# A change to a kernel

A Trainium2 kernel in raw Bass. Each change is traced through the code before it is run; then its result is given, and at the end why.

## The inputs

From the reference program:

~~~python
D_MODEL = 1024
BATCH = 1
SEQ = 256
DEPTH = 2
HEAD_DIM = 64
BRANCH_WIDTH = 512
N_BRANCH = 4
SSM_HEADS = 8
SSM_HEAD_DIM = 64
SSM_INNER = SSM_HEADS * SSM_HEAD_DIM
SSM_GROUPS = 2
SSM_STATE = 128
SSM_CONV = 4
SSM_CHUNK = 256
SSM_CONV_CH = SSM_INNER + 2 * SSM_GROUPS * SSM_STATE
FOX_HEADS = 8
MOBA_HEADS = 8
MOBA_BLOCK = 256
MOBA_TOPK = 3
MOBA_Q_BLOCK = 64
DSA_HEADS = 8
IDX_HEADS = 4
IDX_DIM = 64
DSA_TOPK = 256
Q_BLOCK = 128
ROPE_THETA = 10000.0
FFN_HIDDEN = -(-8 * D_MODEL // (3 * 256)) * 256
EPS = 1e-6
IN_SPLITS = (
    SSM_INNER, SSM_INNER, SSM_GROUPS * SSM_STATE, SSM_GROUPS * SSM_STATE, SSM_HEADS,
    FOX_HEADS * HEAD_DIM, FOX_HEADS * HEAD_DIM, FOX_HEADS * HEAD_DIM, FOX_HEADS,
    MOBA_HEADS * HEAD_DIM, MOBA_HEADS * HEAD_DIM, MOBA_HEADS * HEAD_DIM,
    DSA_HEADS * HEAD_DIM, DSA_HEADS * HEAD_DIM, DSA_HEADS * HEAD_DIM,
    IDX_HEADS * IDX_DIM, IDX_DIM, IDX_HEADS,
)
D_IN = sum(IN_SPLITS)
CTX_LEN = 256
GRID_W = 64
A_HEADS = 4
def setup_inputs(seed=0):
    out = dict(first_inputs(seed))
    for name, value in second_inputs(seed + 1).items():
        if name != "x":
            out[name + "_2"] = value
    return out
def setup_inputs(seed=0):
    import zlib
    import numpy as np
    out = dict(_drawn_inputs(seed))
    spreads = {}
    factors = {'b_gate': 4.639,
     'norm1_g_2': 3.804,
     'ln_v_g_2': 6.679,
     'ln_v_b_2': 8.0,
     'b_s_2': 8.0,
     'q_norm_g_2': 8.0,
     'k_norm_g_2': 8.0,
     'lam_q1_2': 3.173,
     'lam_k1_2': 197.168,
     'lam_q2_2': 6.094,
     'lam_k2_2': 189.168,
     'subln_g_2': 5.692,
     'conv_b_2': 8.0,
     'ln_c_g_2': 8.0,
     'ln_c_b_2': 37.693,
     'ffn_conv_b_2': 8.0,
     'norm2_g_2': 3.944}
    for name, (base, spread) in spreads.items():
        noise = np.random.default_rng([zlib.crc32(name.encode()), seed]).standard_normal(out[name].shape)
        drawn = base * np.exp(spread * noise) if base else spread * noise
        out[name] = jnp.asarray(drawn.astype(out[name].dtype))
    for name, factor in factors.items():
        out[name] = (out[name] * factor).astype(out[name].dtype)
    return out
~~~

## The kernel

This version passes the check below. Parts that the changes do not touch are left out, as marked.

~~~python
import math
from contextlib import ExitStack
import numpy as np
import concourse.bass as bass
from concourse import mybir
ALU = mybir.AluOpType
ACT = mybir.ActivationFunctionType
F32 = mybir.dt.float32
F32R = mybir.dt.float32r
AX_X = mybir.AxisListType.X
P = 128
D = 1024
KD = D // P
SEQ = 256
DEPTH = 2
EPS = 1e-6
NEG = -1e30
NW = 512
HD = 64
HEADS = 8
BW = HEADS * HD
C_Z, C_XBC, C_DT = 0, 512, 1536
C_FOX, C_FF = 1544, 3080
C_MOBA, C_DSA = 3088, 4624
C_IQ, C_IK, C_IW = 6160, 6416, 6480
D_IN = 6484
XBC = 1024
TAPS = 4
IDX_HEADS = 4
KEEP = 64
FFN = 2816
KF = FFN // P
BRANCHES = 4
A_W, B_W, C_W = 256, 512, 256
B_HEADS, B_V, B_QK = 4, 128, 64
C_Q, C_K, C_V, C_C = 512, 1024, 1536, 2048
IN_COLS = 2560
C_CONV = 31
PADC = C_CONV // 2
MODS = 6
RING_W, RING_S, AHEAD = 4, 4, 3
OPERAND_AT, OPERAND_STEP = 384, 512
SLAB_K = 2
FREE_BANKS = (4, 5, 6, 7)
def widths(n):
    return [(a, min(NW, n - a)) for a in range(0, n, NW)]
class Step:
    def __init__(self, kind, n=None, gain=None, x=None, sums0=None, out0=None, used=None, src=None, col=None,
                 waits=None, dst=None, kt=None, bank=None, hi=None, blocks=None, s=None, weight=None, layer=None, row=None,
                 w=None, act=None, tiles=None, banks=None, first=None, last=None, c=None, a=None, evac=None, turned=None,
                 ready=None, l=None, bank_t=None, xs=None, h=None, q=None, sums=None, ybanks=None, heads=None, g=None, br=None,
# ... lines 52 to 54 left out
        self.kind = kind
        self.n, self.gain, self.x, self.sums0, self.out0, self.used, self.src, self.col, self.waits = n, gain, x, sums0, out0, used, src, col, waits
        self.dst, self.kt, self.bank, self.hi, self.blocks, self.s, self.weight, self.layer, self.row = dst, kt, bank, hi, blocks, s, weight, layer, row
        self.w, self.act, self.tiles, self.banks, self.first, self.last, self.c, self.a, self.evac = w, act, tiles, banks, first, last, c, a, evac
        self.turned, self.ready, self.l, self.bank_t, self.xs, self.h, self.q, self.sums, self.ybanks = turned, ready, l, bank_t, xs, h, q, sums, ybanks
        self.heads, self.g, self.br, self.j, self.vcol, self.qt, self.mix, self.x0, self.f = heads, g, br, j, vcol, qt, mix, x0, f
        self.war, self.silu, self.mc, self.gate, self.i, self.k, self.lo, self.halves, self.sq0 = war, silu, mc, gate, i, k, lo, halves, sq0
        self.ssq0, self.t, self.k0, self.sq, self.n0, self.pool, self.split, self.d = ssq0, t, k0, sq, n0, pool, split, d
        self.parts, self.rest, self.rounds = parts, rest, []
        self.after = list(after)
class Planner:
    def __init__(self):
        self.steps = []
        self.uses = [0] * 8
        self.count = {}
        self.gemm_banks = 0
        self.turns = (0, 1, 2, 3)
        self.free = FREE_BANKS
        self.slabs = []
        self.first_slab, self.x_start = {}, {}
        self.dense = []
        self.mod_queue, self.mod_every, self.mod_since, self.mod_bank = [], 0, 0, 0
        self.mod_reads, self.mod_last = [], []
    def bank(self, b):
        k = self.uses[b]
        self.uses[b] += 1
        return (b, k)
    def misc(self):
        return self.bank(self.free[self.tick("free_turn") % len(self.free)])
    def gemm_bank(self):
        self.gemm_banks += 1
        return self.bank(self.turns[(self.gemm_banks - 1) % len(self.turns)])
    def gemm_turn(self):
        self.gemm_banks += 1
        return self.turns[(self.gemm_banks - 1) % len(self.turns)]
    def next_bank(self):
        return self.turns[self.gemm_banks % len(self.turns)]
    def tick(self, name, n=1):
        self.count[name] = self.count.get(name, 0) + n
        return self.count[name]
    def now(self, name):
        return self.count.get(name, 0)
    def add(self, kind, **k):
        st = Step(kind=kind, **k)
        self.steps.append(st)
        return st
def warm(pl, n):
    return Step(kind="warm", n=n, waits=[("psum_free7", pl.uses[7])])
def drained(*banks):
    return [(f"psum_free{b}", k + 1) for b, k in banks]
def interleave(a, b):
    out, i = [], 0
    for n, s in enumerate(a):
        out.append(s)
        while i < len(b) and (i + 1) * len(a) <= (n + 1) * len(b):
            out.append(b[i])
            i += 1
    return out + b[i:]
def weave(slabs, others):
    out, i = [], 0
    for at, st in others:
        while i < min(at, len(slabs)):
            out.append(slabs[i])
            i += 1
        out.append(st)
    return out + slabs[i:]
def riding(slabs, att, splits):
    heads = [n for n, st in enumerate(att) if st.kind == "attn_v"]
    return (slabs[:1] + att[:1] + slabs[1:2] + interleave(slabs[2:-3], att[1:heads[-1]]) + slabs[-3:-2] + att[heads[-1]:]
            + slabs[-2:-1] + splits + slabs[-1:])
def gemm(pl, weight, layer, act, tiles, nk, col0, width, evac, row0=0, kt0=0, ready=(), turned=False, order=None, parts=None, early=0, late=0,
         **more):
    steps = []
    order = order or range(0, nk, SLAB_K)
    hasdict = isinstance(ready, dict)
    held = []
    for c, (a, w) in enumerate(widths(width)):
        banks = []
        for _ in range(w // P if turned else tiles):
            banks.append(pl.gemm_bank())
        for at, k in enumerate(order):
            n = min(SLAB_K, nk - k)
            last = at == len(order) - 1
            st = Step(kind="slab", s=len(pl.slabs), weight=weight, layer=layer, row=row0 + k, n=n, col=col0 + a, w=w,
                      act=act, kt=kt0 + k, tiles=tiles, banks=banks, first=at == 0, last=last, c=c, a=a, evac=evac,
                      turned=turned, **more)
            st.ready = []
            if c == 0 and hasdict:
                st.ready = [w for i in range(n) for w in ready.get(k + i, [])]
            elif c == 0 and at == 0:
                st.ready = list(ready)
            if c == 0 and at < early or a + w == width and at >= len(order) - late:
                st.parts = parts
                held.append(Step(kind="slab_rest", rest=st))
                if isinstance(ready, list) and c == 0:
                    st.ready, held[-1].ready = ([w for i in range(n) for w in half.get(k + i, [])] for half in ready)
            elif isinstance(ready, list) and c == 0 and early:
                st.ready = [w for half in ready for i in range(n) for w in half.get(k + i, [])]
            b, use = banks[-1]
            st.used = (f"psum_full{b}", use + 1) if last else ("slab_used", pl.tick("slab_used"))
            pl.slabs.append(st)
            st.d = len(pl.dense)
            pl.dense.append(st)
            steps.append(st)
            if held and (last or c == 0 and at == early - 1):
                steps += held
                held = []
            if pl.mod_every:
                pl.mod_since += 1
                if pl.mod_queue and pl.mod_since % pl.mod_every == 0:
                    st.after = mod_ride(pl, pl.mod_bank)
                elif pl.mod_since % pl.mod_every == pl.mod_gap:
                    st.after = mod_reader(pl, pl.mod_bank)
            elif (pl.mod_queue or pl.mod_last) and tiles == 2 and st.s >= 3 * RING_W:
                if pl.mod_queue and at % 4 == 0 and at + 3 < len(order):
                    st.after = mod_ride(pl, pl.next_bank())
                elif at % 4 == 2:
                    st.after = mod_reader(pl, pl.next_bank())
    return steps
MOD_COLS = list(range(0, 2 * KD)) + list(range(3 * KD, 5 * KD))
MOD_GATES = (list(range(2 * KD, 3 * KD)), list(range(5 * KD, 6 * KD)))
def mod_ride(pl, bank):
    l, c = pl.mod_queue.pop(0)
    n = len(pl.mod_reads) + len(pl.mod_last)
    st = Step(kind="slab", s=len(pl.slabs), weight="w_mod_2", layer=l, c=c, evac="mod", mc=n, banks=[pl.bank(bank)],
              first=True, last=True, war=pl.mod_reads[n - 2] if n >= 2 else [])
    b, use = st.banks[0]
    st.used = (f"psum_full{b}", use + 1)
    pl.slabs.append(st)
    pl.mod_last.append(st)
    return [st]
def mod_reader(pl, bank):
    if not pl.mod_last:
        return []
    st = pl.mod_last.pop(0)
    l, c, part = st.layer, st.c, st.c // KD
    bk = pl.bank(bank)
    pl.mod_reads.append([(f"psum_full{bk[0]}", bk[1] + 1)])
    if part in (2, 5):
        return [Step(kind="mod_gate", l=l, c=c, mc=st.mc, gate=part // 3, j=c % KD, waits=drained(*st.banks), banks=[bk])]
    steps = [Step(kind="mod_cols", l=l, c=c, mc=st.mc, waits=drained(*st.banks), banks=[bk])]
    if part in (1, 4) and c % KD == KD - 1:
        steps.append(Step(kind="mod_gain", l=l, i=part // 3, waits=drained(bk)))
    return steps
def plan_first(pl):
    pl.mod_queue = [(i, c) for i in range(DEPTH) for c in MOD_COLS]
    for l in range(DEPTH):
        def split(src, col, waits, dst, kt, blocks=2):
            bk = pl.misc()
            return Step(kind="split", src=src, col=col, waits=list(waits), dst=dst, kt=kt, bank=bk,
                        hi=pl.tick("split_hi"), blocks=blocks)
        def split_ready(ss):
            return {s.kt + i: drained(s.bank) for s in ss for i in range(s.blocks)}
        def norm(g):
            n = pl.tick("norms")
            x0 = pl.now("x_new")
            if n > 1:
                pl.steps.append(warm(pl, 14))
            ss = [split("x", 256 * i, [("x_new", x0 - 2 + 2 * (i // 2))], "act", 2 * i) for i in range(4)]
            for st in ss:
                st.gain = g
            pl.steps += ss
            pl.add("norm", n=n, x=x0)
            return n, split_ready(ss)
        def postnorm(g, out):
            n = pl.now("postnorms")
            pl.tick("postnorms")
            for st in out:
                st.g = n
            st = pl.add("postnorm", n=n, gain=g, x0=pl.now("x_new"), mix=drained(*out[-1].banks))
            pl.tick("x_new", 4)
        nm, ready = norm(2 * l)
# ... lines 227 to 229 left out
        def u_upto(col):
            return drained(*u[((col - 1) // NW) * per].banks)
        def branch_splits(n, waits):
            return [split("y", 256 * g, waits, "y%d" % (n % 2), 2 * g) for g in range(2)]
# ... lines 234 to 268 left out
        def head_out(steps):
            return drained(*[s.bank for s in steps if s.kind == "attn_v"][-2:])
        def gates(n, j):
            g = pl.now("gates")
            pl.tick("gates")
            return gemm(pl, "w_gate", l, "act", 2, KD, n * D + j * NW, NW, "gate", g=g, br=n, j=j, i=nm,
                        war=[("merged", merged.get(g - 2, 0))])
        def proj(n, j, ready):
            g = base_gate + 2 * n + j
            ps = gemm(pl, "w_branch", l, "y%d" % (n % 2), 2, BW // P, j * NW, NW, "proj", row0=n * (BW // P),
                      ready=ready, g=g, br=n, j=j)
            if n:
                merged[g] = pl.tick("merged", 2)
            return ps
# ... lines 283 to 302 left out
        for st in moba:
# ... lines 304 to 316 left out
        for st in pl.slabs[first:]:
# ... lines 318 to 324 left out
        nm, ready = norm(2 * l + 1)
        hidden, waiting, ups = [], [], {}
        pl.last_ffn, pl.x_ffn = len(pl.slabs), pl.now("x_new")
# ... lines 328 to 342 left out
            hidden += waiting
        out = gemm(pl, "w_ffn_out", l, "hid", 2, KF, 0, D, "mix", ready=split_ready(hidden))
        pl.steps += weave(out, [(3, st) for st in waiting])
        pl.last_out = out
        postnorm(2 * l + 1, out)
def plan_second(pl):
    assert not pl.mod_queue and not pl.mod_last
    pl.mod_bank, pl.mod_gap, pl.turns = 7, 2, (0, 1, 2, 3)
    def ending(root, splits):
        last = pl.steps.pop()
        pl.steps += [root, last] + splits[:2] + [Step(kind="res_rest", rest=last.rest)]
        return []
    for l in range(DEPTH):
        T = 4 if l == 0 else 2
        pl.x_start[l] = pl.now("x_new")
        def norm(i, tiles, sums, first=False, each=False):
            n = pl.tick("roots2")
            root = Step(kind="norm2", n=n, tiles=tiles, x=pl.now("x_new"), sums=sums, first=first)
            out = pl.tick("xn_out", len(tiles))
            ss = [Step(kind="modsplit", l=l, i=i, k=k, tiles=tiles, bank=pl.misc(), waits=[("xn_out", out)], lo=pl.tick("mod_lo"),
                       q=pl.tick("mod_half"), last=each or k in (2, KD - 2)) for k in range(0, KD, 2)]
            return root, ss, {st.k + i: [("mod_lo", st.lo)] for st in ss for i in range(2)}
        def between(ss):
            return [(0, st) for st in ss[:4]] + [(1, st) for st in ss[4:6]] + [(2, st) for st in ss[6:]]
        lat, ctx = [0, 1], [2, 3]
        now = pl.now("norm2_sums")
        if l == 0:
            end = pl.steps.pop()
            at = pl.steps.index(pl.last_out[10])
            root, c, of_ctx = norm(0, ctx, pl.tick("norm2_sums", 4), each=True)
            pl.steps[at:at] = [Step(kind="ctx_sums", n=now)]
            at = pl.steps.index(pl.last_out[14])
            pl.steps[at:at] = [root]
            root, a, of_lat = norm(0, lat, pl.tick("norm2_sums", 4), first=True)
            pl.steps += c[:2] + [end]
            ss = [(1, c[2]), (1, c[3]), (2, root), (3, a[0]), (3, a[1]), (4, a[2]), (5, a[3])]
            ready = [of_ctx, of_lat]
        else:
            root, a, ready = norm(0, lat, now - 2)
            ss = ending(root, a)
            root, b, of_ctx = norm(0, ctx, now)
            ss += [(1, a[2]), (2, a[3]), (2, root), (4, b[0]), (4, b[1]), (5, b[2]), (6, b[3])]
        pl.first_slab[l] = len(pl.slabs)
        def project(col, tiles, ready=(), **more):
            return gemm(pl, "w_in_2", l, "act2", tiles, KD, col, NW, "p", ready=ready, **more)
        def landed(*products):
            return drained(*[b for g in products for b in g[-1].banks])
        gq = project(C_Q, T, ready, parts=[ctx, lat], early=3 if l == 0 else 0)
        gc = project(C_C, T)
        gk = project(C_K, 4, of_ctx if l else ())
        moved = len(gq) - KD // SLAB_K
        ga = project(0, T)
        gv = project(C_V, 4)
        cglu = Step(kind="cglu", l=l, tiles=T, waits=landed(gc))
        ct = Step(kind="cT", l=l, tiles=T, banks=[pl.misc(), pl.misc()])
        taps = [PADC] + [k for k in range(C_CONV) if k != PADC]
        wide = [Step(kind="c_taps", l=l, tiles=T, banks=ct.banks, n=taps[i:i + 4], last=i + 4 >= C_CONV)
                for i in range(0, C_CONV, 4)]
        slow = [Step(kind="c_taps_slow", l=l, tiles=T, banks=ct.banks, n=taps[i:i + 3]) for i in range(0, C_CONV, 3)]
        qk = []
        for i, (g, tiles, at) in enumerate(((gq, T, 4), (gk, 4, 12))):
            more = dict(l=l, i=i, tiles=tiles, waits=landed(g), sq0=pl.now("qk_sq"))
            pl.tick("qk_sq", tiles)
# ... lines 406 to 409 left out
        def ln(col, g, waits):
            n = pl.tick("lns")
            more = dict(l=l, tiles=T, col=col, g=g, n=n, sq=pl.tick("ln_sq", T), waits=waits)
            return Step(kind="ln", **more), Step(kind="ln_scale", **more)
# ... lines 414 to 425 left out
        pl.turns = (0, 1)
# ... lines 427 to 454 left out
        pl.mod_queue = [(l, c) for c in MOD_GATES[0]]
# ... lines 456 to 470 left out
        pl.turns = (0, 1, 2, 3)
        order = [0, 1, 6, 7, 2, 3, 4, 5]
        cols = [0, P] + [C_Q + P * i for i in range(4)] + [C_C, C_C + P]
        done = {0: drained(*agate.banks), 6: [("csilu_out", l + 1)], 2: [("subln_out", subs[-1].n)]}
        ss = [Step(kind="ysplit", l=l, k=k, col=cols[k], tiles=T, bank=pl.misc(), waits=done.get(k, []),
                   hi=pl.tick("split2_hi")) for k in order]
        def residual(weight, act, nk, g, ready, summed, others=(), order=None):
            out = gemm(pl, weight, l, act, T, nk, 0, D, "res", ready=ready, g=g, order=order, parts=[lat, ctx],
                       late=3 if T == 4 else 0)
            for st in out:
                if st.last:
                    st.x0, st.sums, st.l = pl.now("x_new"), pl.now("norm2_sums"), summed
                    pl.tick("x_new", T)
                    if summed:
                        pl.tick("norm2_sums", T)
            pl.steps += weave(out, others)
        residual("w_out_2", "act2", KD, 0, {st.k: drained(st.bank) for st in ss}, True, between(ss), order[::SLAB_K])
        now = pl.now("norm2_sums")
        if T == 4:
            root, a, ready = norm(1, lat, now - 2)
            ss = ending(root, a)
            root, b, of_ctx = norm(1, ctx, now)
            ready = [ready, of_ctx]
            ss += [(1, a[2]), (2, a[3]), (2, root), (3, b[0]), (3, b[1]), (4, b[2]), (5, b[3])]
        else:
            hot = warm(pl, 24)
            root, a, ready = norm(1, lat, now)
            pl.steps += [root, hot]
            ss = [(0, a[0]), (0, a[1]), (1, a[2]), (2, a[3])]
        pl.mod_queue, pl.mod_every, pl.mod_since = [(l, c) for c in MOD_GATES[1]], 5, 0
        base = pl.now("hid_lo")
        pl.turns, pl.gemm_banks = tuple(range(7)), 0
        for c, (a, w) in enumerate(widths(FFN)):
            n0 = pl.now("hid_lo")
            for weight, evac in (("w_gate_2", "ffg"), ("w_val_2", "ffv")):
                pl.steps += weave(gemm(pl, weight, l, "act2", T, KD, a, w, evac, ready=ready, turned=True, n0=n0,
                                       parts=[lat, ctx], early=3 if T == 4 and c == 0 and weight == "w_gate_2" else 0), ss)
                ready = ss = ()
            pl.tick("hid_lo", w // P)
        assert not pl.mod_queue and not pl.mod_last
        pl.mod_every = 0
        pl.turns = (0, 1, 2, 3)
        residual("w_down_2", "hid2", KF, 1, {k: [("hid_lo", base + k + 1)] for k in range(KF)}, l == 0)
ROWS2 = 1536
COLS2 = 48 + 16 + 4 + 64 + 88
SUB_EXP = 10
CONSTS, PARAMS = 8, 3 + DEPTH
LAM_INIT = [0.8 - 0.6 * math.exp(-0.3 * l) for l in range(DEPTH)]
ROWS = 2 * HEADS + 2 * HEADS + BW
def build(nc, A, out, second=True):
    pl = Planner()
# ... lines 522 to 524 left out
    pl.steps = [one for st in pl.steps for one in [st] + st.after]
    slabs, dense = pl.slabs, pl.dense
    for st in dense:
        name = "slab_split_pool" if st.pool else "slab_split"
        st.split = (name, pl.tick(name))
    used, waiting = -1, []
    for st in pl.steps:
        if st.kind == "slab":
            waiting.append(st.s + AHEAD)
        if st.kind in ("slab", "slab_rest"):
            while waiting and (waiting[0] >= len(slabs) or slabs[waiting[0]].evac == "mod" or slabs[waiting[0]].d - RING_S <= used):
                st.rounds.append(waiting.pop(0))
            of = st.rest or st
            if of.evac != "mod" and (st.rest or not st.parts):
                used = of.d
    with ExitStack() as ctx:
        def sb(name, shape, dt=F32, stack=ctx):
            return stack.enter_context(nc.sbuf_tensor(name, shape, dt))
        sems = {}
        def sem(name):
            if name not in sems:
                sems[name] = ctx.enter_context(nc.semaphore(name))
            return sems[name]
        def need(eng, waits):
            for name, value in waits:
                if value > 0:
                    eng.wait_ge(sem(name), value)
        def fill(eng, bank):
            need(eng, [(f"psum_free{bank[0]}", bank[1])])
        def filled(eng, bank):
            need(eng, [(f"psum_full{bank[0]}", bank[1] + 1)])
        def full(bank):
            return sem(f"psum_full{bank[0]}")
        def free(bank):
            return sem(f"psum_free{bank[0]}")
# ... lines 560 to 583 left out
        def at_offset(name, stack):
            n = (OPERAND_AT - nc.sbuf_base) % OPERAND_STEP
            if n:
                sb(name, [P, n // 4], F32, stack)
        at_offset("pad_common", ctx)
        psum = ctx.enter_context(nc.psum_tensor("psum", [P, 8, 512], F32))
# ... lines 590 to 593 left out
        U = sb("U", [P, 2, D_IN], F32, one)
# ... lines 595 to 638 left out
        def conv(j):
            return U[:, j // 4, C_XBC + (j % 4) * SEQ:C_XBC + (j % 4 + 1) * SEQ]
        def conv_half(t):
            return U[:, t, C_XBC:C_XBC + 4 * SEQ]
        def stationary(act, kt, t, lo):
            if act == "act":
                return (act_l if lo else act_h)[:, kt, t * P:(t + 1) * P]
            if act == "hid":
                return (hid_l if lo else hid_h)[:, kt, t * P:(t + 1) * P]
            if act == "act2":
                return (act2_l if lo else act2_h)[:, kt, t * P:(t + 1) * P]
            if act == "hid2":
                return (hid2_l if lo else hid2_h)[:, kt, t * P:(t + 1) * P]
            o = 4 if act == "y1" else 0
            return (y_l if lo else y_h)[:, o + kt, t * P:(t + 1) * P]
        def split_into(st, lo):
            n = st.blocks
            if st.dst == "act":
                return (act_l if lo else act_h)[:, st.kt:st.kt + n, :]
            if st.dst == "hid":
                return (hid_l if lo else hid_h)[:, st.kt:st.kt + n, :]
            o = 4 if st.dst == "y1" else 0
            return (y_l if lo else y_h)[:, o + st.kt:o + st.kt + n, :]
        def split_from(st, k, t):
            a = st.col + k * P
            if st.src == "x":
                return x[:, t, a:a + P]
            if st.src == "scr":
                return scr[:, t, a:a + P]
            if st.src == "y":
                return ybuf[:, t, a:a + P]
            return hb[:, int(st.src[2]), t, a:a + P]
        def bank3(bk, n=2):
            return psum[:, bk[0], 0:n * SEQ].rearrange("p (k n) -> p k n", k=n)
        one.close()
        two = ctx.enter_context(ExitStack())
        act2_h = sb("act2_h", [P, KD, 4 * P], F32R, two)
        act2_l = sb("act2_l", [P, KD, 4 * P], F32R, two)
        gates2 = sb("gates2", [P, 2, 2, D], F32, two)
        with ExitStack() as own:
            hid2_h = sb("hid2_h", [P, KF, 4 * P], F32R, own)
            hid2_l = sb("hid2_l", [P, KF, 4 * P], F32R, own)
            ft = sb("ft", [P, 4, 4 * P], F32, own)
        p = sb("p", [P, 4, IN_COLS], F32, two)
        kT = sb("kT", [P, B_HEADS, 4 * P], F32, two)
        qT = sb("qT", [P, B_HEADS, 4 * P], F32, two)
        rows2 = sb("rows2", [P, ROWS2], F32, two)
        wsT = sb("wsT", [P, 4, P], F32, two)
        e2 = sb("e2", [P, 2, 2, 4 * P], F32, two)
        aT = sb("aT", [P, 2, 4 * P], F32, two)
        cin = sb("cin", [P, 2, 4 * P], F32, two)
        cacc = sb("cacc", [P, 2, 4 * P], F32, two)
        ssq = sb("ssq", [P, 4 * 16], F32, two)
        ssq_b = sb("ssq_b", [P, 4 * 4], F32, two)
        held = sb("held", [P, 4 * 4], F32, two)
        lnm = sb("lnm", [P, 4], F32, two)
        lns = sb("lns", [P, 4], F32, two)
        lam = sb("lam", [P, 4], F32, two)
        lamp = sb("lamp", [P, 2, B_QK], F32, two)
        nm2 = sb("nm2", [P, 4, 2], F32, two)
        rs2 = sb("rs2", [P, 4, 2], F32, two)
        ri2 = sb("ri2", [P, 4, 3], F32, two)
        sq = e2[:].rearrange("p i m n -> p (i m n)").rearrange("p (t n) -> p t n", t=2)
        spin = aT[:].rearrange("p i n -> p (i n)")
        mt = cacc
        lnsq = sb("lnsq", [P, 4, A_W], mybir.dt.bfloat16, two)
        ctmp = sb("ctmp", [P, 3, 4 * P], F32, two)
        sqb = sb("sqb", [P, B_W], mybir.dt.bfloat16, two)
        def bmod(l):
            return cols2[:, l, 0:48]
        def ng(l):
            return cols2[:, l, 48:64].rearrange("p (i k) -> p i k", i=2)
        def bs(l, h):
            return cols2[:, l, 64 + h:65 + h]
        def ctap(l, b, k):
            return cols2[:, l, 68 + b * 32 + k:69 + b * 32 + k]
        def ftap(l, kb, k):
            return cols2[:, l, 132 + kb * 4 + k:133 + kb * 4 + k]
        def lnrow(g):
            return rows2[:, g * 256:(g + 1) * 256]
        qkg = rows2[:, 1024:1152].rearrange("p (i d) -> p i d", i=2)
        subg = rows2[:, 1152:1280]
        lamv = rows2[:, 1280:1536].rearrange("p (a b d) -> p a b d", a=2, b=2)
        def tap_views(st, b, k):
            n, d = st.tiles * P, k - PADC
            o, src = (c[:, b, 0:n].rearrange("p (s n) -> p s n", n=SEQ) for c in (cacc, cin))
            to, fr = slice(max(0, -d), SEQ - max(0, d)), slice(max(0, d), SEQ + min(0, d))
            return o[:, :, to], src[:, :, fr], ctap(st.l, b, k)
        def turned_rows(st):
            m = p[:, 3, 0:2 * NW] if st.l == st.i == 0 else mt[:, :, :].rearrange("p a n -> p (a n)")
            m = m[:, (st.lo % 2) * NW:(st.lo % 2 + 1) * NW].rearrange("p (k n) -> p k n", k=2)
            a = st.tiles[0] * P
            return m, lambda rows: rows[:, st.k:st.k + 2, a:a + SEQ]
        def lower_halves(eng, st):
            eng.wait_ge(sem("slab_rounded"), st.d + 1)
            i = st.d % RING_S
            eng.tensor_tensor(wlo[:, i, 0:st.n, 0:st.w], wraw[:, st.s % RING_W, 0:st.n, 0:st.w],
                              whi[:, i, 0:st.n, 0:st.w].bitcast(F32), ALU.subtract).then_inc(sem(st.split[0]), 1)
        conv_first = [st for st in pl.steps if st.kind == "conv"][0]
        block = ctx.enter_context(nc.Block())
        GAINS = ["norm_mix_post", "norm_ffn_post"]
        @block.sync
        def _(sp):
# ... lines 742 to 744 left out
            def load_parameters():
                o = P
                for t, n, parts in ((tri, P, P), (ones, P, P), (cmask, 3 * P, P), (smask, 3 * P, P), (cossin, 128, P),
# ... lines 748 to 751 left out
                    elif t is cossin2:
                        dst = dst.rearrange("p a b c d -> p (a b c d)")
                    sp.dma_start(dst, A["consts"][0:parts, o:o + n]).then_inc(sem("consts_landed"), 16)
                    o += n
                sp.dma_start(cpar[:, :, :, :], A["conv_cols"].rearrange("l p j k -> p l j k")
# ... lines 757 to 765 left out
            def load_gain(n):
                if n >= 1:
                    need(sp, users[n - 1].mix)
                g = users[n].gain
                sp.dma_start(gains[:, 0, :], A[GAINS[g % 2]][g // 2].partition_broadcast(P)
                             ).then_inc(sem("gain_landed"), 16)
            def load_layer(l):
                need(sp, [("x_new", pl.x_start[l])])
                for g in range(2):
                    row = A["b_mod_2"][l, (2 + 3 * g) * D:(3 + 3 * g) * D]
                    for i in range(2):
                        sp.dma_start(gates2[:, g, i, :], row.partition_broadcast(P)).then_inc(sem("rows2_landed"), 16)
                sp.dma_start(rows2[:, :], A["rows_2"][l].partition_broadcast(P)).then_inc(sem("rows2_landed"), 16)
                sp.dma_start(wsT[:, :, :], A["w_s_turned"][l]).then_inc(sem("rows2_landed"), 16)
# ... lines 780 to 814 left out
        def _(pool):
            steps = taps_done = 0
            def done(ins):
                nonlocal steps
                steps += 1
                ins.then_inc(sem("pool_step"), 1)
                pool.wait_ge(sem("pool_step"), steps)
            def rstds(out, ssq, width, ready):
                done(pool.tensor_scalar(out, ssq, 1.0 / width, EPS, ALU.mult, ALU.add))
                pool.tensor_tensor(out, out, minus_half[:, 0:out.shape[1]], ALU.pow).then_inc(sem(ready), 1)
# ... lines 825 to 827 left out
            for st in pl.steps:
# ... lines 829 to 857 left out
                if st.kind == "c_taps_slow":
                    need(pool, drained(*st.banks))
                    for k in st.n:
# ... lines 861 to 867 left out
                        part = part[:, :, 0:o.shape[2]]
                        pool.tensor_tensor(o, o, part, ALU.add).then_inc(sem("c_added"), 1)
                        pool.wait_ge(sem("c_added"), taps_done)
                if st.kind == "ln":
# ... lines 872 to 876 left out
                if st.kind == "rope":
                    need(pool, st.waits + [("roped", st.n)])
                    for t in range(2):
                        for h0 in range(0, st.heads, 8):
# ... lines 881 to 893 left out
                            if t == 1 and h0 + n == st.heads:
                                last.then_inc(sem("roped"), 1)
                            else:
                                done(last)
        @block.scalar
        def _(act):
            taps_done = 0
            def round_slab(s):
                if s >= len(slabs) or slabs[s].evac == "mod":
                    return
                st, d = slabs[s], slabs[s].d
                act.wait_ge(sem(f"slab_landed{s % RING_W}"), 16 * (s // RING_W + 1))
                if d >= RING_S:
                    need(act, [dense[d - RING_S].used])
                nc.scalar.activation(whi[:, d % RING_S, 0:st.n, 0:st.w], wraw[:, s % RING_W, 0:st.n, 0:st.w],
                                     ACT.Copy).then_inc(sem("slab_rounded"), 1)
            def residual_squares(st, tiles):
                for t in tiles:
                    act.wait_ge(sem("x_new"), st.x0 + t + 1)
                    need(act, [("norm2_sums", st.sums + max(0, t - 1))])
                    nc.scalar.activation(ft[:, 2 + t % 2, :], x[:, t, st.a:st.a + st.w], ACT.Square,
                                         accum_out=sums4[:, t, st.c:st.c + 1]).then_inc(sem("norm2_sums"), 1)
            act.wait_ge(sem("start_landed"), 16 * 3)
            round_slab(0)
            for st in pl.steps:
                if st.kind == "norm" and st.n == 1:
                    for s in range(1, AHEAD):
                        round_slab(s)
                if st is conv_first:
                    act.wait_ge(sem("params_landed"), 16 * PARAMS)
                for s in st.rounds:
                    round_slab(s)
                if st.kind == "slab":
                    if not st.last:
                        continue
                    if st.evac == "u":
                        act.wait_ge(sem("rstd_ready"), st.i)
                        filled(act, st.banks[0])
                        nc.scalar.activation(U[:, 0, st.a:st.a + st.w], psum[:, st.banks[0][0], 0:st.w],
                                             ACT.Copy, scale=rstd[:, 0:1]).then_inc(free(st.banks[0]), 1)
                    if st.evac == "gate":
                        for t in range(2):
# ... lines 936 to 989 left out
                if st.kind == "modsplit":
# ... lines 991 to 998 left out
                    act.wait_ge(sem("mod_own"), st.q)
                    nc.scalar.activation(h(act2_h), m, ACT.Copy).then_inc(free(st.bank), 1)
                if st.kind == "ysplit":
                    filled(act, st.bank)
# ... lines 1003 to 1152 left out
        def _(dve):
            steps = 0
            def step(ins):
                nonlocal steps
                steps += 1
                ins.then_inc(sem("dve_step"), 1)
            def settle():
                dve.wait_ge(sem("dve_step"), steps)
            def split_slab(s):
                if s < len(slabs) and slabs[s].evac != "mod" and not slabs[s].pool:
                    lower_halves(dve, slabs[s])
            def residual_sum(st, tiles):
                for t in tiles:
                    bk = st.banks[t]
                    filled(dve, bk)
                    need(dve, [("x_new", st.x0 + max(0, t - 1))])
                    r, c = ft[:, t % 2, 0:st.w], slice(st.a, st.a + st.w)
                    dve.tensor_tensor(r, psum[:, bk[0], 0:st.w], gates2[:, st.g, t // 2, c], ALU.mult
                                      ).then_inc(free(bk), 1)
                    need(dve, drained(bk))
                    dve.tensor_tensor(x[:, t, c], x[:, t, c], r, ALU.add).then_inc(sem("x_new"), 1)
            def lower_rows(st):
                m, h = turned_rows(st)
                need(dve, drained(st.bank))
                dve.tensor_tensor(h(act2_l), m, h(act2_h).bitcast(F32), ALU.subtract).then_inc(sem("mod_lo"), 1)
            held_rows = None
            step(dve.memset(work[:, :, :], 0.0))
# ... lines 1180 to 1182 left out
            for st in pl.steps:
                if st.kind == "norm" and st.n == 1:
                    for s in range(1, AHEAD):
                        split_slab(s)
                if st is conv_first:
                    dve.wait_ge(sem("consts_landed"), 16 * CONSTS)
                    dve.wait_ge(sem("params_landed"), 16 * PARAMS)
                for s in st.rounds:
                    split_slab(s)
                if st.kind == "slab":
                    if not st.last:
                        continue
                    if st.evac == "u":
                        dve.wait_ge(sem("rstd_ready"), st.i)
                        filled(dve, st.banks[1])
                        dve.tensor_scalar(U[:, 1, st.a:st.a + st.w], psum[:, st.banks[1][0], 0:st.w], rstd[:, 1:2],
                                          None, ALU.mult).then_inc(free(st.banks[1]), 1)
                    if st.evac == "gate":
                        i = st.g % 2
# ... lines 1202 to 1422 left out
                if st.kind == "ln":
                    T = st.tiles
# ... lines 1425 to 1432 left out
                if st.kind == "ln_scale":
                    T = st.tiles
# ... lines 1435 to 1455 left out
                if st.kind == "postnorm":
                    need(dve, st.mix)
                    dve.wait_ge(sem("prstd_ready"), st.n + 1)
                    for a in range(0, D, NW):
                        for t in range(2):
                            dve.scalar_tensor_tensor(x[:, t, a:a + NW], staged[st.gain % 2][:, t, a:a + NW], prstd[:, t:t + 1],
                                                     x[:, t, a:a + NW], ALU.mult, ALU.add).then_inc(sem("x_new"), 1)
                if st.kind == "split":
                    dve.wait_ge(sem("split_hi"), st.hi)
                    if st.gain is None:
                        dve.tensor_tensor(split_into(st, True), bank3(st.bank, st.blocks),
                                          split_into(st, False).bitcast(F32), ALU.subtract).then_inc(free(st.bank), 1)
                    else:
                        for k in range(2):
# ... lines 1470 to 1648 left out
        def _(pe):
            def dot(out, lhsT, rhs, start=True, stop=True):
                return nc.tensor.matmul(out, lhsT, rhs, start=start, stop=stop)
            def turn(out, src):
                return nc.tensor.transpose(out, src, ident[:, :])
            def products(st, part):
                i = st.d % RING_S
                for t in range(st.tiles) if part is None else st.parts[part]:
# ... lines 1657 to 1666 left out
                    if st.last:
                        ins.then_inc(full(bk), 1)
                if not st.last and part != 0:
                    ins.then_inc(sem("slab_used"), 1)
            def turned_products(st, part):
                i = st.d % RING_S
                tiles = range(st.tiles) if part is None else st.parts[part]
                cols = slice(tiles[0] * P, (tiles[-1] + 1) * P)
                for j, bk in enumerate(st.banks):
                    if st.first and part != 1:
                        fill(pe, bk)
                    out = psum[:, bk[0], cols]
                    for k in range(st.n):
                        hi, lo = (w[:, i, k, j * P:(j + 1) * P] for w in (whi, wlo))
                        dot(out, hi, act2_h[:, st.kt + k, cols], st.first and k == 0 and part != 1, False)
                        dot(out, hi, act2_l[:, st.kt + k, cols], False, False)
                        ins = dot(out, lo, act2_h[:, st.kt + k, cols], False, st.last and k == st.n - 1)
                    if st.last and part != 0:
                        ins.then_inc(full(bk), 1)
                if not st.last and part != 0:
                    ins.then_inc(sem("slab_used"), 1)
            pe.wait_ge(sem("start_landed"), 16 * 3)
            for st in pl.steps:
                if st is conv_first:
                    pe.wait_ge(sem("consts_landed"), 16 * CONSTS)
                if st.kind == "slab" and st.evac == "mod":
                    pe.wait_ge(sem("cond_silu"), 1)
                    pe.wait_ge(sem(f"slab_landed{st.s % RING_W}"), 16 * (st.s // RING_W + 1))
# ... lines 1695 to 1712 left out
                if st.kind == "mod_cols":
                    need(pe, st.waits)
                    fill(pe, st.banks[0])
                    dot(psum[:, st.banks[0][0], 0:2], modrow[:, st.mc % 2, :], stream[:, :]).then_inc(full(st.banks[0]), 1)
                if st.kind == "mod_gate":
                    need(pe, st.waits)
# ... lines 1719 to 1810 left out
                if st.kind == "decay_sum":
# ... lines 1812 to 1815 left out
                    dot(psum[:, b, n:2 * n], ones[:, :], da16[:, 0, :], True, False)
                    dot(psum[:, b, n:2 * n], tri[:, :], da16[:, 1, :], False, True).then_inc(full(st.bank), 1)
                if st.kind == "decay_turn":
                    need(pe, drained(st.bank))
# ... lines 1820 to 1823 left out
                if st.kind == "cb":
                    pe.wait_ge(sem("conv_silu"), 3 * st.l + 2)
                    for g, bk in enumerate(st.banks):
                        fill(pe, bk)
                        dot(psum[:, bk[0], 0:SEQ], conv(4 + g)[:, 0:P], conv(6 + g))
                        dot(psum[:, bk[0], SEQ:SEQ + P], conv(4 + g)[:, P:], conv(6 + g)[:, P:]).then_inc(full(bk), 1)
                    for t, bk in enumerate(st.xs):
                        fill(pe, bk)
# ... lines 1832 to 1839 left out
                if st.kind == "ssm_b":
# ... lines 1841 to 1850 left out
                    if h == HEADS - 1:
                        first.then_inc(full(st.ybanks[0]), 1)
                        last.then_inc(full(st.ybanks[1]), 1)
                    else:
                        last.then_inc(sem("ssm_head"), 1)
                if st.kind == "attn_s":
                    need(pe, st.waits)
# ... lines 1858 to 1874 left out
                if st.kind == "attn_v":
# ... lines 1876 to 1880 left out
                    dot(o[:, HD:], pt[:, P:2 * P], v0, True, False)
                    dot(o[:, HD:], pt[:, 2 * P:], v1, False, True).then_inc(full(st.bank), 1)
                if st.kind == "idxT":
                    need(pe, st.waits)
# ... lines 1885 to 1923 left out
def prepare(inputs):
    f = {k: np.asarray(v) for k, v in inputs.items()}
    A = {k: f[k] for k in ("x", "norm_mix_post", "norm_ffn_post", "w_in", "w_gate",
                           "b_gate", "w_branch", "w_out", "w_ffn_in", "w_ffn_out")}
    cols = np.concatenate([f["conv_w"], f["conv_b"][:, None]], 1)
# ... lines 1929 to 1938 left out
    def column(v, *shape):
        v = v.reshape(DEPTH, -1, v.shape[-1] // P, P).transpose(0, 3, 2, 1)
        return v.reshape(DEPTH, P, -1)
# ... lines 1942 to 1951 left out
def kernel(**inputs):
    import concourse.bacc as bacc
    from concourse.bass_utils import run_bass_kernel_spmd as run
    nc = bacc.Bacc("TRN2", target_bir_lowering=False, num_devices=1, dynamic_dma_scratch_size=1024)
    arrays = prepare(inputs)
    A = {k: nc.dram_tensor("in_" + k, v.shape, mybir.dt.from_np(v.dtype), kind="ExternalInput").ap() for k, v in arrays.items()}
    out = nc.dram_tensor("out", (1, SEQ, D), F32, kind="ExternalOutput").ap()
    build(nc, A, out, second=True)
    return run(nc, [{"in_" + k: v for k, v in arrays.items()}], core_ids=[0]).results[0]["out"]
~~~

## The check

Each version is built for the chip and then run in the instruction-level simulator with its race detector on. The run must end, and the outputs must be finite and agree with the reference within bounds. A version can fail by a data race, a semaphore race, a deadlock, NaN or inf, wrong values, a read of memory that it has not written, or a refusal by the build. The simulator fills memory that was never written with NaN and refuses most reads of bytes that still belong to an earlier tile. The race detector takes semaphore waits and drains, with what follows from them, as order. Queue order serves between TensorE's matmuls and transposes, except in the row-tile case below; on another engine it does not order a compute instruction's write after an earlier compute instruction's read, whatever the distance. It also counts as data races, when nothing orders them, two engines on one PSUM bank and 32-partition quadrant, reads included; two matmuls from different row tiles of one tiling mode into one bank and quadrant; and two Pool instructions in which different Q7 cores both read or both write the same 16 partitions, the cores being counted from each operand's start partition. A wait on an engine's compute instruction covers its earlier compute instructions. Most reads of SBUF or PSUM bytes last written under another tensor's name are refused, padding included.

## Change 1, to the kernel above

~~~diff
--- before.py
+++ after.py
@@ -145,12 +145,12 @@
                 st.ready = list(ready)
             if c == 0 and at < early or a + w == width and at >= len(order) - late:
                 st.parts = parts
-                held.append(Step(kind="slab_rest", rest=st))
+                held.append(Step(kind="slab_rest", rest=st, banks=banks))
                 if isinstance(ready, list) and c == 0:
                     st.ready, held[-1].ready = ([w for i in range(n) for w in half.get(k + i, [])] for half in ready)
             elif isinstance(ready, list) and c == 0 and early:
                 st.ready = [w for half in ready for i in range(n) for w in half.get(k + i, [])]
-            b, use = banks[-1]
+            b, use = banks[-1 if turned or not st.parts else st.parts[-1][-1]]
             st.used = (f"psum_full{b}", use + 1) if last else ("slab_used", pl.tick("slab_used"))
             pl.slabs.append(st)
             st.d = len(pl.dense)
@@ -349,8 +349,9 @@
     assert not pl.mod_queue and not pl.mod_last
     pl.mod_bank, pl.mod_gap, pl.turns = 7, 2, (0, 1, 2, 3)
     def ending(root, splits):
-        last = pl.steps.pop()
-        pl.steps += [root, last] + splits[:2] + [Step(kind="res_rest", rest=last.rest)]
+        two = pl.steps[-2:]
+        del pl.steps[-2:]
+        pl.steps += [root] + two[:1] + splits[:2] + two[1:] + [Step(kind="res_rest", rest=two[1].rest)]
         return []
     for l in range(DEPTH):
         T = 4 if l == 0 else 2
@@ -375,19 +376,19 @@
             pl.steps[at:at] = [root]
             root, a, of_lat = norm(0, lat, pl.tick("norm2_sums", 4), first=True)
             pl.steps += c[:2] + [end]
-            ss = [(1, c[2]), (1, c[3]), (2, root), (3, a[0]), (3, a[1]), (4, a[2]), (5, a[3])]
+            ss = [(1, c[2]), (1, c[3]), (2, root), (3, a[0]), (3, a[1]), (4, a[2]), (4, a[3])]
             ready = [of_ctx, of_lat]
         else:
             root, a, ready = norm(0, lat, now - 2)
             ss = ending(root, a)
             root, b, of_ctx = norm(0, ctx, now)
-            ss += [(1, a[2]), (2, a[3]), (2, root), (4, b[0]), (4, b[1]), (5, b[2]), (6, b[3])]
+            ss += [(1, a[2]), (1, a[3]), (2, root), (4, b[0]), (4, b[1]), (5, b[2]), (5, b[3])]
         pl.first_slab[l] = len(pl.slabs)
         def project(col, tiles, ready=(), **more):
             return gemm(pl, "w_in_2", l, "act2", tiles, KD, col, NW, "p", ready=ready, **more)
         def landed(*products):
             return drained(*[b for g in products for b in g[-1].banks])
-        gq = project(C_Q, T, ready, parts=[ctx, lat], early=3 if l == 0 else 0)
+        gq = project(C_Q, T, ready, parts=[ctx, lat], early=4 if l == 0 else 0)
         gc = project(C_C, T)
         gk = project(C_K, 4, of_ctx if l else ())
         moved = len(gq) - KD // SLAB_K
@@ -491,7 +492,7 @@
             ss = ending(root, a)
             root, b, of_ctx = norm(1, ctx, now)
             ready = [ready, of_ctx]
-            ss += [(1, a[2]), (2, a[3]), (2, root), (3, b[0]), (3, b[1]), (4, b[2]), (5, b[3])]
+            ss += [(1, a[2]), (1, a[3]), (2, root), (3, b[0]), (3, b[1]), (4, b[2]), (4, b[3])]
         else:
             hot = warm(pl, 24)
             root, a, ready = norm(1, lat, now)
@@ -504,7 +505,7 @@
             n0 = pl.now("hid_lo")
             for weight, evac in (("w_gate_2", "ffg"), ("w_val_2", "ffv")):
                 pl.steps += weave(gemm(pl, weight, l, "act2", T, KD, a, w, evac, ready=ready, turned=True, n0=n0,
-                                       parts=[lat, ctx], early=3 if T == 4 and c == 0 and weight == "w_gate_2" else 0), ss)
+                                       parts=[lat, ctx], early=4 if T == 4 and c == 0 and weight == "w_gate_2" else 0), ss)
                 ready = ss = ()
             pl.tick("hid_lo", w // P)
         assert not pl.mod_queue and not pl.mod_last
@@ -679,6 +680,7 @@
             hid2_h = sb("hid2_h", [P, KF, 4 * P], F32R, own)
             hid2_l = sb("hid2_l", [P, KF, 4 * P], F32R, own)
             ft = sb("ft", [P, 4, 4 * P], F32, own)
+            mt = sb("mt", [P, 2, 4 * P], F32, own)
         p = sb("p", [P, 4, IN_COLS], F32, two)
         kT = sb("kT", [P, B_HEADS, 4 * P], F32, two)
         qT = sb("qT", [P, B_HEADS, 4 * P], F32, two)
@@ -700,7 +702,6 @@
         ri2 = sb("ri2", [P, 4, 3], F32, two)
         sq = e2[:].rearrange("p i m n -> p (i m n)").rearrange("p (t n) -> p t n", t=2)
         spin = aT[:].rearrange("p i n -> p (i n)")
-        mt = cacc
         lnsq = sb("lnsq", [P, 4, A_W], mybir.dt.bfloat16, two)
         ctmp = sb("ctmp", [P, 3, 4 * P], F32, two)
         sqb = sb("sqb", [P, B_W], mybir.dt.bfloat16, two)
@@ -725,7 +726,7 @@
             to, fr = slice(max(0, -d), SEQ - max(0, d)), slice(max(0, d), SEQ + min(0, d))
             return o[:, :, to], src[:, :, fr], ctap(st.l, b, k)
         def turned_rows(st):
-            m = p[:, 3, 0:2 * NW] if st.l == st.i == 0 else mt[:, :, :].rearrange("p a n -> p (a n)")
+            m = mt[:, :, :].rearrange("p a n -> p (a n)")
             m = m[:, (st.lo % 2) * NW:(st.lo % 2 + 1) * NW].rearrange("p (k n) -> p k n", k=2)
             a = st.tiles[0] * P
             return m, lambda rows: rows[:, st.k:st.k + 2, a:a + SEQ]
~~~

### Trace

1. The hunks in order:
 - `gemm`: `slab_rest` steps carry `banks`. `st.used` of a split last slab names the bank of the last tile of the second part (not when `turned`).
 - `ending`: the last two steps are lifted, and two splits go between them instead of after the last one.
 - Layer 0: `a[3]` weaves at 4, not 5. Layer 1: `a[3]` at 1 and `b[3]` at 5.
 - `gq`: `early` goes from 3 to 4 when `l == 0`.
 - FFN of layer 0: `a[3]` at 1, `b[3]` at 4, and `early` goes from 3 to 4 for the first `w_gate_2`.
 - `mt` becomes its own tensor `[P, 2, 4*P]` in `own`. The alias `mt = cacc` and the `p[:, 3, ...]` case in `turned_rows` go.

2. Space and placement of `mt`. In `own`: `hid2_h` 22*512*4 = 45056, `hid2_l` 45056, `ft` 8192, `mt` 4096. So `mt` lies at 98304..102400 from the base of `own`. The tensors allocated after `own` closes start at the same base: `p` 40960, `kT` 49152, `qT` 57344, `rows2` 63488, `wsT` 65536, `e2` 73728, `aT` 77824, `cin` 81920, `cacc` 86016, the small ones through `ri2` about 87072, `lnsq` 89120, `ctmp` 95264, `sqb` 96288. A few pad bytes do not reach 98304, so no phase-two tensor shares bytes with `mt`. The phase peak grows by 4096 bytes. The shared tensors are left out, so the total cannot be formed.

3. Does `mt` meet live phase-one bytes? `two` starts where `one` did; `act2_h`, `act2_l` and `gates2` take 49152 bytes, so `mt` lies 147456..151552 above that base. Layer 0's first context splits run inside the tail of phase one. The phase-one layout after `U` is left out, so whether something live ends above 147456 cannot be decided here. It remains a risk and no finding.

4. `ending`. With 22 rows of K there are 11 slabs per width, and `late=3` makes the tail s8, s9, s10, r8, r9, r10. The two lifted steps are r9 and r10. The new order is root, r9, a0, a1, r10, `res_rest`. The root needs the latent sums, which come from s10's first part, not from r10. PE reaching a0 before r10 waits on `xn_out`, which r10 does not feed. The splits write latent columns of `act2`, while r10 reads context columns. `two[1].rest` is s10, as the old `last.rest` was. This holds.

5. `st.used` for `gq`. `parts=[ctx, lat]`, so `parts[-1][-1]` is 1 and bank 1 is named. The second part (tiles 0, 1) finishes last, at bank 1. For `late` residuals `parts=[lat, ctx]` gives tile 3, which equals `banks[-1]`. In the turned product, `if st.last and part != 0: ins.then_inc(full(bk), 1)` fills every bank only in the rest, and `banks[-1]` is last. Correct.

6. Step order of `gq` now. There are KD / SLAB_K = 4 slabs. `if held and (last or c == 0 and at == early - 1)` flushes at `at` 3: s0 s1 s2 s3 r0 r1 r2 r3. `gq[-1]` is therefore r3, and `landed(gq)` reads its new `banks`. Before the change the order was s0 s1 s2 r0 r1 r2 s3, and s3, the last, was never split.

7. Ring slots. `RING_S` is 4, so four half-used slabs fill it. At s0's step, round s3 needs d3-4 <= used, where `used` is d0-1: granted. s4's round needs d0 <= used and is held until r0. No cycle on the ring.

8. The weave for layer 0: `(1,c2) (1,c3) (2,root) (3,a0) (3,a1) (4,a2) (4,a3)` gives s0, c2, c3, s1, root, s2, a0, a1, s3, a2, a3, r0, r1, r2, r3. `ready` is `[of_ctx, of_lat]`: the s steps wait for context rows, the r steps for latent rows. r2 (k 4, 5) waits for a2's `mod_lo`, r3 (k 6, 7) for a3's.

9. Who drains s3, and when? On ACT and DVE alike: `if st.kind == "slab": if not st.last: continue`, then branches on `st.evac`. s3 has `last=True`, so its "p" evacuation belongs to s3's place in whichever of the two streams holds it, ahead of a2 and a3. The diff adds no handler on `slab_rest`. The body of the "p" branch is left out; in the visible branches an evacuation calls `filled(...)` before it reads the bank, which waits `psum_full >= use + 1`. Only ACT, DVE or both can drain, since GpSimd has no PSUM access.

10. Does that wait close a cycle? Banks 0 and 1 (latent tiles) are first incremented by `full` at r3, the only latent pass with `st.last`. r3 waits for a3's `mod_lo`, and r2 for a2's. That increment comes from DVE's `lower_rows`, which subtracts `act2_h` written by ACT at the modsplit step: `act.wait_ge(sem("mod_own"), st.q)` and then the copy into `act2_h`. If ACT evacuates a latent tile, ACT stands at s3 and never writes a2's `act2_h`. If DVE does, DVE stands at s3 and never issues a2's `lower_rows`. Both engines take the step list in order, and the Trainium skill's PSUM page says the ScalarE and VectorE queues are strict FIFO, so neither passes its blocked wait. PE waits at r2 for `mod_lo`, and the evacuating engine waits for bank 0 or 1. That is a cycle, whichever engine drains the tile.

11. Could the hidden branch skip the second part? The only split evacuation in the printed plan is `res_rest`, built in `ending` for residuals. Nothing like it follows `gq`. Were "p" to drain only the first part, tiles 0 and 1 would need a later step, and none is planned, so `landed(gq)` on banks 0 and 1 would then hang too. A drain hung on `slab_rest` in unseen lines would escape, but the old kernel never had a split last "p" slab to need one.

12. The FFN repeats the shape. The order is s0, a2, a3, s1, root, s2, b0, b1, s3, b2, b3, r0..r3. `turned_products` signals every bank only at r3. The "ffg" drain at s3, if it waits for its banks, stands in front of b2 and b3, which r2 and r3 need. It is a second cycle of the same kind, met later.

13. `turned_rows` with the new `mt`: halves of 512 elements alternate by `st.lo % 2` within 1024 elements per partition, in bounds. The rows are written under `mt` before `lower_rows` and the ACT copy read them.

14. Weighing: the `mt` placement against phase one and the space total stay open. The blocked evacuation of the first layer-0 `gq` product follows on every schedule from the step order and the printed `last` gate, and comes before the FFN case. The forecast is a hang, with an unseen handler as the main way out.

Verdict before the run: it deadlocks (chance of passing: 23 in 100).

### Result

The version deadlocked.

~~~text
DeadlockException: Deadlock detected!
simulate(): machine quiescent with 29 timeline(s) still parked — deadlock:
  core 0 I-1805: parked on SemWait { wait: SyncWait { sync_type: semaphore, id: 140, ant_name: Some("qk_ssq"), wait_mode: sem_ge_imm, wait_value: Some(1), wait_reg: None }, receive_overhead_ns: 35 }
  core 0 I-18237: parked on SemWait { wait: SyncWait { sync_type: semaphore, id: 172, ant_name: Some("mod_lo"), wait_mode: sem_ge_imm, wait_value: Some(7), wait_reg: None }, receive_overhead_ns: 12 }
  core 0 I-4292: parked on SemWait { wait: SyncWait { sync_type: semaphore, id: 109, ant_name: Some("psum_full0"), wait_mode: sem_ge_imm, wait_value: Some(110), wait_reg: None }, receive_overhead_ns: 8 }
[cut]
~~~

## Why change 1 failed

Another version passed the same check. Against the failing version:

~~~diff
--- before.py
+++ after.py
@@ -924,6 +924,10 @@
                     act.wait_ge(sem("params_landed"), 16 * PARAMS)
                 for s in st.rounds:
                     round_slab(s)
+                if st.kind == "slab" and st.parts and st.evac != "res":
+                    continue
+                if st.kind == "slab_rest" and st.rest.evac != "res":
+                    st = st.rest
                 if st.kind == "slab":
                     if not st.last:
                         continue
@@ -1190,6 +1194,10 @@
                     dve.wait_ge(sem("params_landed"), 16 * PARAMS)
                 for s in st.rounds:
                     split_slab(s)
+                if st.kind == "slab" and st.parts and st.evac != "res":
+                    continue
+                if st.kind == "slab_rest" and st.rest.evac != "res":
+                    st = st.rest
                 if st.kind == "slab":
                     if not st.last:
                         continue
@@ -1681,7 +1689,7 @@
                         hi, lo = (w[:, i, k, j * P:(j + 1) * P] for w in (whi, wlo))
                         dot(out, hi, act2_h[:, st.kt + k, cols], st.first and k == 0 and part != 1, False)
                         dot(out, hi, act2_l[:, st.kt + k, cols], False, False)
-                        ins = dot(out, lo, act2_h[:, st.kt + k, cols], False, st.last and k == st.n - 1)
+                        ins = dot(out, lo, act2_h[:, st.kt + k, cols], False, st.last and k == st.n - 1 and part != 0)
                     if st.last and part != 0:
                         ins.then_inc(full(bk), 1)
                 if not st.last and part != 0:
~~~

With `early=4`, the last `gq` slab s3 is split. The four latent passes, the `slab_rest` steps r0 to r3, follow it, while `(4, a[2]), (4, a[3])` sits after s3 and before them. ACT and DVE skip a slab only on `if not st.last: continue`, so whichever of them evacuates "p" (the branch is left out) does so at s3. Banks of tiles 0 and 1 become full only in r3.

Context splits take `mod_lo` 1 to 4 and latent ones 5 to 8, so a2 is 7. The message shows the wait on `mod_lo` 7, which is r2's (likely PE), and a wait on `psum_full0` 110, likely the evacuation. The evacuating engine cannot reach a2, r2 waits for a2, and r3 queues behind r2. The `qk_ssq` wait is likely downstream.

Before the change s3 was unsplit, and a2 and a3 stood before it (after r0 and r1), so its drain blocked nothing needed.

Hunks 1 and 2 cure it: both engines pass a split non-"res" slab and evacuate at its `slab_rest`, after a2 and a3. The deciding rule is the code's step order plus the skill's strict FIFO for ScalarE and VectorE. A chip would hang too: the semaphore waits can never be met (not run).

The trace in hindsight. The forecast was right. Step 10 decided it, on the drain placed by steps 8 and 9. Step 7 is false in "held until r0": the `while` runs before `used = of.d`, so r0 still sees `used` at d0-1 and s4's round is granted at r1. Its conclusion on the ring stands. Step 4 counts only the `w_down_2` call of `ending`, where r10 reads `hid2`, not `act2`; the `w_out_2` call, with four slabs per width, it leaves untraced. Steps 8 to 11 leaned on left-out weaving and the unseen "p" branch, as 9 and 11 said of the branch; the parked waits fit both, and the cure bears them out. Step 12's FFN cycle was masked by the first; the passing version does not have it, since hunks 1 and 2 also cover "ffg". The doubts of steps 2 and 3, space and `mt` placement, are settled for the simulator: the passing version keeps `mt`.

To carry over. When a change splits a product's last slab into an early and a deferred pass, check that every engine's evacuation of the banks that the deferred pass fills stands behind the steps whose output that pass waits for.
